# A change to a kernel

A Trainium2 kernel in raw Bass. Each change is traced through the code before it is run; then its result is given, and at the end why.

## The inputs

From the reference program:

~~~python
D_MODEL = 1024
BATCH = 1
SEQ = 256
DEPTH = 4
GRID_W = 64
CTX_LEN = 256
N_MIXERS = 3
EPS = 1e-6
NEG_INF = -1e30
ROPE_BASE = 10000.0
ADA_STD = 0.02
A_HEADS = 16
A_KV_HEADS = 4
A_HEAD_DIM = 64
A_WINDOW = 128
A_BLOCK = 128
A_WIDTH = A_HEADS * A_HEAD_DIM
A_KV_WIDTH = A_KV_HEADS * A_HEAD_DIM
A_IN = 2 * A_WIDTH + 2 * A_KV_WIDTH
B_HEADS = 8
B_NOPE = 128
B_ROPE = 64
B_VDIM = 128
B_Q_RANK = 256
B_KV_RANK = 128
B_BLOCK = 128
B_WIDTH = B_HEADS * B_VDIM
B_IN = B_Q_RANK + B_KV_RANK + B_ROPE + B_WIDTH
C_HEADS = 4
C_QK_DIM = 128
C_V_DIM = 256
C_QK_WIDTH = C_HEADS * C_QK_DIM
C_WIDTH = C_HEADS * C_V_DIM
C_CONV = 5
C_CHUNK = 128
C_IN = 2 * C_QK_WIDTH + 3 * C_WIDTH + 4 * C_HEADS
F_BIAS = 3.0
DEPTH_2 = 1
HEAD_DIM = 64
NSA_HEADS = 8
NSA_KV_GROUPS = 2
SWA_HEADS = 8
SWA_KV_GROUPS = 2
FOX_HEADS = 8
MIX_WIDTH = 8 * HEAD_DIM
N_BRANCH = 3
Q_BLOCK = 128
CMP_LEN = 32
CMP_STRIDE = 16
CMP_HIDDEN = 256
SLC_LEN = 64
SLC_TOPK = 8
NSA_WINDOW = 256
SWA_WINDOW = 128
def setup_inputs(seed=0):
    out = dict(first_inputs(seed))
    for name, value in second_inputs(seed + 1).items():
        if name != "x":
            out[name + "_2"] = value
    return out
def setup_inputs(seed=0):
    import zlib
    import numpy as np
    out = dict(_drawn_inputs(seed))
    spreads = {}
    factors = {'l0_sink': 8.0,
     'l1_g_qa': 3.462,
     'l3_sink': 8.0,
     'norm_mix_2': 3.319,
     'qk_gain_2': 5.247,
     'cmp_pos_2': 4.487,
     'sinks_2': 22.164,
     'conv_b_2': 6.197,
     'norm_ffn_2': 4.503}
    for name, (base, spread) in spreads.items():
        noise = np.random.default_rng([zlib.crc32(name.encode()), seed]).standard_normal(out[name].shape)
        drawn = base * np.exp(spread * noise) if base else spread * noise
        out[name] = jnp.asarray(drawn.astype(out[name].dtype))
    for name, factor in factors.items():
        out[name] = (out[name] * factor).astype(out[name].dtype)
    return out
~~~

## The kernel

This version passes the check below. Parts that the changes do not touch are left out, as marked.

~~~python
import math
from contextlib import ExitStack
from itertools import islice
import numpy as np
import concourse.bass as bass
from concourse import mybir
from concourse.alu_op_type import AluOpType as ALU
ACT = mybir.ActivationFunctionType
AX = mybir.AxisListType
F32 = mybir.dt.float32
F32R = mybir.dt.float32r
BF16 = mybir.dt.bfloat16
D = 1024
EPS = 1e-6
NEG = -1e30
LAT, CTX = (0, 1), (2, 3)
# ... lines 17 to 46 left out
    def add(name, src, cols, ks, rows, pick=None):
        lay = _blocks(cols, ks)
        nb = len(cols) * rows // (128 * ks)
        w[name] = (src, (lambda a, lay=lay, pick=pick: lay(pick(a) if pick else a)), nb, ks * len(cols[0]))
    both = lambda a, b: np.concatenate([_r(a, b), _r(1024 + a, 1024 + b)])
# ... lines 52 to 96 left out
    tok = np.arange(256)
# ... lines 98 to 108 left out
        for lc in range(2):
# ... lines 110 to 191 left out
class Net:
    def __init__(self, nc, ctx, dram):
        self.nc, self.ctx, self.dram, self.w = nc, ctx, dram, dram["w"]
        self.pos = (nc.sbuf_base + 31) // 32 * 32
        self.tensors, self.sems, self.scratches = {}, {}, {}
        self.value, self.fences, self.order = {}, {}, []
        self.ps = ctx.enter_context(nc.psum_tensor("ps", [128, 8, 512], F32))
        self.place()
# ... lines 200 to 211 left out
    def new(self, name, shape, dt=F32):
        return self.at(name, shape, dt, self.here(4 * int(np.prod(shape[1:]))))
# ... lines 214 to 217 left out
    def place(self):
# ... lines 219 to 225 left out
        self.X = self.new("x", [128, 4, D])
        cst, col = self.new("cst", [128, CONST_W]), self.new("col", [128, COL_W])
        self.cst, self.col = cst, col
        self.cc = self.new("cc", [128, 2, 8])
        self.c = {k: cst[:, a:a + m] for k, (a, m) in CONST_AT.items() if a < CONST_W}
        self.v = {k: col[:, a:a + m] for k, (a, m) in COL_AT.items()}
        self.identr = self.new("identr", [128, 128], F32R)
        self.maskb = self.at("maskb", [128, 2, 128], BF16, self.here(512))
        self.identb = self.at("identb", [128, 128], BF16, self.here(256))
# ... lines 235 to 241 stand in the diff
        at = self.here(4 * D)
        self.gt_at = at
        self.gt, self.gtl = self.at("gt_rows", [128, 256], F32, at), self.at("gt_rest", [128, 256], F32R, at)
        self.mod = [self.new(f"mod{i}", [128, 2, 8, 2]) for i in range(2)]
        self.base = self.pos
        self.wm = self.at("wmask", [128, 256], F32, self.base + 114 * 1024)
    def bank(self, b, n=512, dt=F32):
        v = self.ps[:, b, 0:n]
        return v if dt is F32 else v.bitcast(dt)
    def known(self, key):
        if key is None:
# ... lines 253 to 257 left out
        if key[0] in ("w_rounded", "w_rest"):
# ... lines 259 to 262 left out
class Banks:
    def __init__(self):
        self.held, self.freed = [False] * 8, [[] for _ in range(8)]
        self.given, self.n = [0] * 8, 0
    def take(self, pool):
        free = [b for b in pool if not self.held[b]]
# ... lines 269 to 272 left out
    def give(self, b, *keys):
        assert self.held[b]
        self.n += 1
        self.held[b], self.freed[b], self.given[b] = False, list(keys), self.n
class Block:
# ... lines 278 to 284 stand in the diff
def drain(gen):
    for _ in gen:
# ... lines 287 to 325 left out
TRANS = (4, 5)
ATT = (6, 7)
class Steps:
    name = None
    def __init__(self, n, e):
        self.n, self.e, self.W, self.B = n, e, Weights(self), Banks()
        self.dry = isinstance(e, Dry)
        self.count, self.waited, self.at_fence, self.newest = {}, {}, 0, None
        self.dense, self.ahead = DENSE, AHEAD
        self.xtok, self.stage_tok, self.stage_n = {}, [None, None], 0
        self.gt_free, self.gt_tok, self.G_tok = None, [], []
        self.mod_ready, self.mod_last, self.mod_read = {}, {}, None
        self.ctok = [("d_cst",), ("d_col",)]
        self.i_tok = [("begin", "const")]
    def take(self, pool):
        return self.B.take(pool)
    def give(self, b, *keys):
        self.B.give(b, *keys)
    def wait_ge(self, *keys):
        for sem, v in [] if self.dry else self.n.known(list(keys)):
            if self.waited.get(id(sem), 0) < v:
                self.waited[id(sem)] = v
                self.e.wait_ge(sem, v)
    def mark(self, *key):
        sem = self.n.sem(f"{key[0]}_{self.name}")
        self.count[key[0]] = self.count.get(key[0], 0) + 1
        self.n.value[key] = self.newest = (sem, self.count[key[0]])
        return sem, 1
# ... lines 354 to 366 left out
    rows_sq = rows_mean = rows_scale = rows_turn = rows_affine = rows_split = idle
# ... lines 368 to 427 left out
        wait, blocks = [], list(blocks)
# ... lines 429 to 485 left out
        for kp in range(n * g, n * g + n):
# ... lines 487 to 489 left out
        then, wait = [], []
# ... lines 491 to 527 left out
    def turn(p, i, og, post, rows, order=(LAT, CTX), beside=None):
        first, second = order
        half = p.dense_tok(f"l{i}_out", 0, 8, 2, 512, og, singles(first + second), post.evac(0))
# ... lines 531 to 535 left out
        half = p.dense_tok(f"l{i}_out", 4, 8, 2, 512, og, singles(first + second), post.evac(1))
# ... lines 537 to 540 left out
        post.hold = second[1]
        for kp in range(4):
# ... lines 543 to 552 left out
        rows.free = p.fence()
        post.free = [post.free, rows.free]
    def begin_proj(p, first, rows, second=CTX):
        tiles(first, 1)
        for kp in range(4):
# ... lines 558 to 560 left out
    def layer_first(p, base, m):
        r = p.rows_of(0, base, 0, 32, None, 4)
        places = [base + 1024 * k for k in (52, 56, 60, 64, 68, 72, 76, 80, 84, 88, 92, 96, 115, 119, 123)]
# ... lines 564 to 570 stand in the diff
        for t in LAT + CTX:
            drain(upto(mod, 1))
# ... lines 573 to 577 left out
        for kp in range(4):
# ... lines 579 to 591 left out
    def rows_of(p, i, base, kb, tmp, free, nx=2, hf=None):
        at = lambda name, shape, dt, k: p.n.at(f"l{i}_{name}", shape, dt, base + int(k * 1024))
        hT = Parts(at("hTh", [128, 8, 512], F32R, kb), at("hTl", [128, 8, 512], F32R, kb + 16))
        hf = tmp + 4 * nx if hf is None else hf
        mod = p.n.mod[i % 2]
        return Rows(p, i, hT, [at(f"xn{x}", [128, D], F32, tmp + 4 * x) for x in range(nx)],
                    [at(f"hf{x}", [128, 512], F32, hf + 2 * x) for x in range(2)], free, TRANS,
                    lambda k, lc: mod[:, 1, k, lc:lc + 1], lambda k, lc: mod[:, 0, k, lc:lc + 1])
    def plain_rows(p, name, base, kb, tmp, hf, f):
        at = lambda nm, shape, dt, k: p.n.at(f"{name}_{nm}", shape, dt, base + int(k * 1024))
        hT = Parts(at("hTh", [128, 8, 256], F32R, kb), at("hTl", [128, 8, 256], F32R, kb + 8))
# ... lines 603 to 609 stand in the diff
        G = [at(f"G{x}", [128, D], F32, k) for x, k in enumerate((g0, g1))]
        gpost, gth = at("gpost", [128, D], F32, gpost), at("gth", [128, 256], F32R, gth)
        junk, yg = [at(f"junk{x}", [128, 512], F32, junk + 2 * x) for x in range(2)], at("yg", [128, ntiles, D], F32, yg)
        return (G, gpost, gth), Post(p, i, G, yg, junk)
    def layer_gqa(p, i, base, hT, m, mix=None):
# ... lines 615 to 631 left out
        gate, post = p.ends(i, base, 97 if i == 3 else 0, len(m.tiles))
        groups = [(i, "gate")] if i == 3 else [(0, "gate"), (1, 0), (1, 1)]
        rest = m.attention(1, (2, 3), m.Pt[1], m.PT[1], f, 4, 3)
# ... lines 635 to 639 left out
        post.tail, post.tail_steps = both(), 8
# ... lines 641 to 646 left out
        post.free = [m.soft.out, p.gt_free]
        return post
    def layer_mla(p, base, rows):
        hT = rows.hT
# ... lines 651 to 654 left out
        for half in range(2):
# ... lines 656 to 663 left out
        gate, post = p.ends(1, base, 0, len(m.tiles), (80, 84, 96, 100, 92, 104))
        gate = Gate(p, 1, *gate, lambda: m.s_last[3, CTX[-1]])
        post.tail, post.tail_steps = m.attention(f), 6
        p.dense = PAIR
        weave(upto(post.tail, 32), p.ada(PAIR, [(2, 0), (1, "gate"), (2, 1)], gate), 16, 26)
        post.free = [m.s_last[7, CTX[-1]], p.gt_free]
        return m, post
    def layer_mlstm(p, base, rows):
        hT = rows.hT
# ... lines 673 to 693 left out
        gate, post = p.ends(2, base, 0, len(m.tiles), (97, 105, 109, 28, 113, 48))
# ... lines 695 to 697 left out
        gate.free = p.fence()
# ... lines 699 to 701 left out
        lat = m.finish(LAT, f, TRANS)
        p.dense = DENSE
        post.free = f
        return m, post, lat
    def last_out(p, name, x, evac, rows, post=None, mix=None):
        half = p.dense_tok(name, 0, 8, 2, 512, x, [LAT], evac(0))
        if post:
# ... lines 709 to 714 stand in the diff
        rows.norm((0,))
        return half
    def added(p, name, half):
        def evac(t, b, tok):
# ... lines 719 to 725 stand in the diff
        post.hold = 1
        drain(half)
# ... lines 728 to 742 left out
        for kp in range(1, 4):
# ... lines 744 to 753 left out
        m.sq[1] = m.at("sq2", [128, 512], F32, 113)
# ... lines 755 to 769 left out
        rows = p.plain_rows("f", base, 65, 81, 89, p.fence())
        half = p.last_out("m_out", m.acc, lambda half: p.added("m_out", half), rows)
        drain(upto(half, 2))
        for kp in range(4):
# ... lines 774 to 778 left out
        for kp in range(4):
            rows.at((1,), kp)
        hT = rows.hT
# ... lines 782 to 794 left out
        for half in range(2):
# ... lines 796 to 804 left out
        hT, m = p.layer_first(base, m)
        post = p.layer_gqa(0, base, hT, m)
        rows = p.rows_of(1, base, 64, 96, None)
        p.turn(0, m.out_parts(), post, rows)
        m, post = p.layer_mla(base, rows)
        rows = p.rows_of(2, base, 0, 66, None)
        p.turn(1, m.out_parts(), post, rows)
        m, post, lat = p.layer_mlstm(base, rows)
        rows = p.rows_of(3, base, 65, 121, p.fence(), hf=40)
# ... lines 814 to 820 left out
        post = p.layer_gqa(3, base, rows.hT, m, mix)
        rows = p.plain_rows("m", base, 65, 89, 36, None)
        half = p.last_out("l3_out", m.out_parts(), post.evac, rows, post, mix)
        rows = p.second_mix(base, mix, rows, half, post)
        p.second_ffn(base, rows)
class Weights:
    def __init__(self, p):
        self.p, self.order, self.split_n = p, [], 0
        self.rounded = self.done = 0
    def next(self, name, i, ks, cols, raw=False, ahead=AHEAD):
        n, b = self.p.n, Block()
        b.j, b.name, b.i, b.words = len(self.order), name, i, ks * cols
        b.is_raw, b.free = raw, None
# ... lines 834 to 840 left out
        b.ready = [("loaded", b.j)] if raw else [("w_rounded", b.nsplit), ("w_rest", b.nsplit)]
# ... lines 842 to 848 left out
        b.raw, b.ready = t[:].rearrange("p (k n) -> p k n", k=ks), [("d_aside", i)]
# ... lines 850 to 862 left out
class Gate:
    def __init__(self, p, i, G, gpost, gth, free):
        self.p, self.i, self.G, self.gpost, self.gth = p, i, G, gpost, gth
        if not callable(free):
            self.start(free)
        else:
            self.late = free
    def start(self, free):
        self.free, self.late = free, None
# ... lines 872 to 875 left out
    def step(self, x, pool):
# ... lines 877 to 882 left out
        lc, b = (x - 1) // 2, (x - 1) % 2
        bank = p.take(pool)
        p.gt_free, g = ("gate", "spread", i, x), ("gate", "G", i, x)
        p.gate_spread(self, bank, lc, b, p.gt_free, g)
# ... lines 887 to 904 stand in the diff
        b = p.take(self.pool)
        p.rows_turn(self, ts, kp, b)
        for t in ts:
            self.turned[t % len(self.xn)] = ("rows", "turn", i, kp, t)
        tok = ("rows", "turn", i, kp, ts[-1])
# ... lines 910 to 924 stand in the diff
        self.hold, self.a, self.due = None, [None, None], set()
        self.tail, self.tail_steps = None, 0
    def evac(self, half):
        p, i = self.p, self.i
        def f(t, b, tok):
            a, v = ("post", "sq", i, half, t), ("post", "gated", i, half, t)
            p.post_sq(self, a, t, b, half, tok, self.a[t % 2])
            self.a[t % 2] = a
            p.post_gate(self, v, t, b, half, a, list(p.G_tok))
            p.give(b, a, v)
            p.post_mean(self, t, half, a)
            if half:
                p.post_rstd(self, t)
                self.due.add(t)
                if t != self.hold:
                    self.add(t)
# ... lines 941 to 947 stand in the diff
        self.p, self.tag, self.P, self.fence, self.out = p, tag, P, fence, fence
        self.free, self.tok, self.was, self.at = [None] * len(P), {}, {}, {}
# ... lines 950 to 954 left out
    def peak(self, u, b, tok, nh, w, scale, sink=None):
        self.at[u] = b, nh, w, scale, sink
        self.p.soft_peak(self, u, b, nh, w, tok, self.was.get(u - 16))
    def expo(self, u):
        b, nh, w, scale, sink = self.at[u]
# ... lines 960 to 967 left out
    def scale(self, u):
        self.p.soft_scale(self, u, self.at[u][1], self.at[u][2])
        self.tok[u] = self.was[u] = self.key("scaled", u)
        del self.at[u]
# ... lines 972 to 980 left out
class Later:
# ... lines 982 to 1005 left out
        key = (self.i, name, t)
        st = [("stack", "h", *key), ("stack", "l", *key)]
# ... lines 1008 to 1021 left out
    def gated(self, b, tok, k, t, x, oh, ol, s_last):
# ... lines 1023 to 1026 left out
        def rest():
# ... lines 1028 to 1031 left out
class Gqa(Later):
    def __init__(self, p, i, base, last):
        n = p.n
        self.p, self.i, self.last = p, i, last
        self.tiles = LAT if last else LAT + CTX
        self.T = 128 * len(self.tiles)
        kb = (dict(k=0, V=16, q=20, z=36, qs=46, A=54) if last else dict(q=32, k=64, V=80, z=84, qs=100, A=108))
        kb.update(og=44 if last else 114, P=115, PT=123, sink=129, P1=46 if last else 100)
        at = lambda name, shape, dt, k, o=0: n.at(f"l{i}_{name}", shape, dt, base + int((kb[k] + o) * 1024))
        self.qT = at("qT", [128, 16, self.T], F32R, "q")
        self.kT = [at(f"kT{s}", [128, 4, 512], F32R, "k", 8 * x) for x, s in enumerate("hl")]
        self.Vt = at("V", [128, 4, 256], F32, "V")
        self.zT = at("zT", [128, 8, self.T], F32, "z")
        self.qs = [at(f"qs{x}", [128, 1024], F32R, "qs", 4 * x) for x in range(2)]
        self.A = [at(f"ropeA{x}", [128, 512], F32, "A", 2 * x) for x in range(2)]
        self.Bt = at("ropeB", [128, 512], F32, "A", 4)
        self.ogf = [at(f"ogf{x}", [128, 128], F32, "og", 0.5 * x) for x in range(2)]
        self.sink = at("sink", [128, 32], F32, "sink")
        self.Pt = [[at(f"P{x}", [128, 512], F32, "P", 2 * x) for x in range(4)],
                   [at(f"P1{x}", [128, 512], F32, "P1", 2 * x) for x in range(6)]]
        stage = [n.at(f"l{i}_PTs{x}", [128, 512], F32, n.stage_at + 2048 * x) for x in range(2)]
        self.PT = [[at(f"PT{x}", [128, 512], F32, "PT", 2 * x) for x in range(3)] + stage,
                   [at(f"PT1{x}", [128, 512], F32, "PT", 2 * x - 2) for x in range(4)]]
        self.tmp, self.qs_free, self.x = [None, None], [None, None], 0
        self.ktok, self.vtok, self.qtok, self.ztok = {}, {}, {}, {}
        self.later, self.f_tok, self.og_tok = [], [None, None], {}
# ... lines 1058 to 1104 left out
    def attention(self, call, groups, P, PT, fence, lead, lag):
# ... lines 1106 to 1124 left out
        def values(g, j, t, src):
            b = p.take(ATT)
            k, sl = 2 * g + j, slice(t * 128, t * 128 + 128)
# ... lines 1128 to 1133 left out
    def out_parts(self):
        class View:
            def __init__(s, q, off):
                s.q, s.off = q, off
# ... lines 1138 to 1141 left out
        o.tok = self.og_tok
        return o
class Mla(Later):
    tiles, i = LAT + CTX, 1
    def __init__(self, p, base):
        self.p = p
        at = lambda name, shape, dt, kb: p.n.at(f"l1_{name}", shape, dt, base + int(kb * 1024))
        self.zT = at("zT", [128, 8, 512], F32, 0)
        self.pe = at("kpe", [128, 2, 512], F32R, 16)
        self.lat = [at(f"lat{s}", [128, 3, 512], F32R, 20 + 6 * x) for x, s in enumerate("hl")]
        self.qn = [at(f"qn{s}", [128, 8, 512], F32R, 32 + 16 * x) for x, s in enumerate("hl")]
        self.qr = at("qr", [128, 8, 512], F32R, 64)
        self.kn = [at(f"kn{s}", [128, 8, 512], F32R, 80 + 16 * x) for x, s in enumerate("hl")]
        self.Vt = at("V", [128, 4, 1024], F32, 112)
        self.qs = [at(f"qs{x}", [128, 1024], F32R, 108 + 4 * x) for x in range(2)]
        self.A = [at(f"ropeA{x}", [128, 512], F32, 116 + 2 * x) for x in range(2)]
        self.Bt = at("ropeB", [128, 512], F32, 120)
        self.xa = [at(f"xa{x}", [128, 384], F32, 122 + 1.5 * x) for x in range(2)]
        self.lf = [at(f"lf{x}", [128, 384], F32, 125 + 1.5 * x) for x in range(2)]
        self.Pt = [at(f"P{x}", [128, 512], F32, 20 + 2 * x) for x in range(4)]
        self.PT = [at(f"PT{x}", [128, 512], F32, 28 + 2 * x) for x in range(2)]
        self.ogf = [at(f"ogf{x}", [128, 128], F32, 128 + 0.5 * x) for x in range(2)]
        self.tmp, self.qs_free, self.x = [None, None], [None, None], 0
        self.later, self.ztok, self.s_last = [], {}, {}
        self.ptok, self.qtok, self.ktok, self.vtok, self.qrtok = {}, {}, {}, {}, {}
    def latents(self, hT, fence):
# ... lines 1168 to 1174 left out
        def normed(t, b, tok):
# ... lines 1176 to 1187 left out
            def tr():
                s0 = slice(t * 128, t * 128 + 128)
                b = p.take(TRANS)
                tk, f, hl = ("mla", "turn", t), ("mla", "lf", t), ("mla", "lat", t)
# ... lines 1192 to 1224 left out
    def queries(self, fence):
# ... lines 1226 to 1231 left out
        rest = p.dense_ch("l1_uqn", 0, 2, 2, 512, self.qa, 0, 512, self.split_to("qn", self.qn, self.qtok, fence))
# ... lines 1233 to 1246 left out
    def attention(self, fence):
# ... lines 1248 to 1265 left out
        def values(h, t, x):
# ... lines 1267 to 1270 left out
            sl = slice(t * 128, t * 128 + 128)
# ... lines 1272 to 1275 left out
        o.tok = self.og_tok
        return o
class Mlstm(Later):
# ... lines 1279 to 1282 left out
    def __init__(self, p, base):
# ... lines 1284 to 1295 left out
        self.rows = {k: at("r_" + k, [64, 512], F32, 103.5 + 2 * x) for x, k in enumerate(self.ROWS)}
# ... lines 1297 to 1308 left out
        self.hf = [at(f"fhf{x}", [128, 512], F32, 101 + 2 * x) for x in range(2)]
# ... lines 1310 to 1343 left out
        free = {"xp": [None, None], "cu": None}
# ... lines 1345 to 1395 left out
        dtok, at, bank = {}, {}, {}
# ... lines 1397 to 1465 left out
        hf_tok = [None, None]
# ... lines 1467 to 1476 left out
        for kp in range(4):
# ... lines 1478 to 1492 left out
            def __init__(s, pT, x):
                s.pT, s.x = pT, x
# ... lines 1495 to 1499 left out
        o.tok = self.ptok
        return o
class Units:
    def __init__(self, p, P, PT):
        self.p, self.P, self.PT, self.NP, self.NPT = p, P, PT, len(P), len(PT)
        self.p_free, self.pt_free = [None] * self.NP, [None] * self.NPT
        self.u, self.was = 0, {}
# ... lines 1507 to 1511 left out
    def peak(self, q, kh, kl, bias, pool, toks, btok, fence, sink=None, gate=None):
# ... lines 1513 to 1530 left out
    def scale(self, u):
        d = self.at[u]
        self.p.un_scale(self, d)
        d["p"] = self.was[d["u"]] = ("unit", "scaled", d["u"])
# ... lines 1535 to 1547 left out
class Mixers(Later):
    def __init__(self, p, base):
# ... lines 1550 to 1564 left out
        self.sq = [at("sq0", [128, 512], F32, 109), at("sq1", [128, 512], F32, 55.5)]
        P = [at(f"P{x}", [128, 386], F32, 117 + 1.53125 * x) for x in range(6)]
        PT = [n.at(f"m_PT{x}", [128, 384], F32, n.x_ctx + 2048 + 1536 * x) for x in range(4)]
# ... lines 1568 to 1583 left out
        new = lambda name, shape, o: n.at(f"m_{name}", shape, F32, n.x_ctx + o)
# ... lines 1585 to 1609 left out
    def bias(self, kind, fence):
        self.p.mix_bias(self, kind, fence)
    def normed(self, key, ps, nh, tok, fence, gain=None):
# ... lines 1613 to 1617 left out
        scale = lambda: p.norm_scale(self, key, x, nh, gain)
# ... lines 1619 to 1636 left out
        st = [("stack", "h", "m", kind + "k", t), ("stack", "l", "m", kind + "k", t)]
# ... lines 1638 to 1768 left out
    def attend(self, kind, fence, lead):
# ... lines 1770 to 1777 left out
        def peak(u):
# ... lines 1779 to 1781 left out
            if kind == "c":
# ... lines 1783 to 1785 left out
                bias, j = (self.cb[x][:, 0:128], self.cb[x][:, 128:384]), h
            else:
                T = self.BT[kind]
                bias, btok, j = (T[:, h, 128:256], T[:, h, :]), ("d_bias", kind), (h // 4) + 2 * w
# ... lines 1790 to 1848 left out
            def add():
                key = ("merge", "sum", kind, k)
                p.br_add(self, key, kind, k, v, self.a_tok[k])
                self.a_tok[k] = self.g_free[k] = key
# ... lines 1853 to 1861 left out
class Ffn:
    def __init__(self, p, base, f):
        self.p, self.f = p, f
        at = lambda nm, shape, dt, k: p.n.at(f"f_{nm}", shape, dt, base + int(k * 1024))
        self.ff = Parts(at("ffh", [128, 22, 256], F32R, 0), at("ffl", [128, 22, 256], F32R, 22))
        self.xp = [at(f"xp{x}", [128, 258], F32, 97 + 1.0625 * x) for x in range(4)]
        self.y = [at(f"y{x}", [128, 256], F32, 102 + x) for x in range(4)]
        self.ft = [at(f"ft{x}", [128, 256], F32, 106 + x) for x in range(4)]
        self.up = {}
# ... lines 1871 to 1878 left out
        b, tok = self.up.pop(k)
# ... lines 1880 to 1882 left out
    def rest(self, k):
# ... lines 1884 to 1886 left out
class Tensor(Steps):
    name = "pe"
    def mm(p, out, lhsT, rhs, start, stop):
        return p.e.matmul(out, lhsT, rhs, start=start, stop=stop)
    def tr(p, out, a, ident):
        return p.e.transpose(out, a, ident)
    def dense_rows(p, key, c, hT, b, q, t, nk, ks, cols, last):
        out, sl = p.n.bank(b, cols), slice(t * 128, t * 128 + 128)
# ... lines 1895 to 1903 stand in the diff
    def dense_cols(p, key, c, hT, b, k, g, t0, ntok, ks):
# ... lines 1905 to 1914 stand in the diff
        n = p.n
# ... lines 1916 to 1921 left out
    def ada_turn(p, key, mb, s, w, v):
        n, out = p.n, p.n.bank(mb)
        p.wait_ge(v, p.ctok, p.B.freed[mb])
# ... lines 1925 to 1927 left out
    def gate_spread(p, gate, bank, lc, b, tok, g):
        n, i = p.n, gate.i
        p.wait_ge(("gate", "h", i), p.i_tok, p.B.freed[bank])
        for y in range(2):
            j, out = 2 * b + y, n.bank(bank)[:, 256 * y:256 * y + 256]
            sel = n.selr[:, 2 * j + lc:2 * j + lc + 1].to_broadcast([128, 128])
# ... lines 1934 to 1937 left out
    def rows_turn(p, rows, ts, kp, b):
        n, i, w, nx = p.n, rows.i, 128 * len(ts), len(rows.xn)
# ... lines 1940 to 1946 stand in the diff
    def soft_turn(p, soft, tok, u, nb, b):
# ... lines 1948 to 1960 left out
        n, ps, s0 = p.n, p.n.bank(b), slice(t * 128, t * 128 + 128)
# ... lines 1962 to 1994 left out
        ps, s0, ks = p.n.bank(b, nk), slice(t * 128, t * 128 + 128), slice(k0, 512)
# ... lines 1996 to 2009 left out
        for k, (src, key) in enumerate((("u", "u"), ("e", "e"), ("nm", "nm"), ("a", "a"))):
# ... lines 2011 to 2141 left out
    def un_values(p, U, key, ds, V, out, start, stop, vtok, freed):
        for c in range(2):
            for a, d in ds:
                PT = U.PT[d["u"] % U.NPT]
                q0, sl = (0, slice(0, 256)) if c == 0 else (128, slice(256, 384))
# ... lines 2147 to 2154 left out
class Scalar(Steps):
    name = "act"
    def f(p, out, a, func, bias=0.0, scale=1.0, accum=None):
        if func == ACT.Copy:
            return p.e.activation(out, a, func, scale=scale)
        if accum is None:
            return p.e.activation(out, a, func, bias=bias, scale=scale)
        return p.e.activation(out, a, func, bias=bias, scale=scale, accum_out=accum)
    def copy(p, out, a, scale=1.0):
        return p.f(out, a, ACT.Copy, scale=scale)
# ... lines 2165 to 2173 left out
    def condition(p):
        p.wait_ge(("d_cc",))
        p.f(p.n.cu[:], p.n.cc[:], ACT.Tanh, scale=0.5).then_inc(*p.mark("begin", "tanh"))
# ... lines 2177 to 2187 left out
        rows = p.n.dram[f"l{i}_b_ada"][2048:3072].rearrange("(j c) -> j c", j=4)
        p.wait_ge(list(p.gt_tok))
        p.e.dma_start(p.n.gt[2:99:32, :], rows).then_inc(*p.landed("d_gate_bias", i))
# ... lines 2191 to 2206 stand in the diff
        p.f(post.junk[t % 2][:], p.n.bank(b), ACT.Square, accum=ss[:, half:half + 1]).then_inc(*p.mark(*key))
    def out_store(p, t, half, xtok):
        n, sl = p.n, slice(half * 512, half * 512 + 512)
        p.wait_ge(xtok)
        p.e.dma_start(n.dram["out"][0][t * 128:t * 128 + 128, sl], n.X[:, t, sl]).then_inc(*p.landed("d_out", t, half))
    def soft_exp(p, soft, u, b, nh, w, scale, sink, free):
        P, ps = soft.P[u % len(soft.P)], p.n.bank(b, nh * w)
        nm, sm, e = (soft.stat(u, k, nh) for k in range(1, 4))
        p.wait_ge(soft.key("neg", u), free, soft.fence)
        for j in range(nh):
            a = p.f(P[:, j * w:j * w + w], ps[:, j * w:j * w + w], ACT.Exp, bias=nm[:, j:j + 1], scale=scale, accum=sm[:, j:j + 1])
# ... lines 2218 to 2234 left out
    def silu_gate(p, key, v, z, b, T, tok, fence):
        p.wait_ge(tok, fence)
        p.f(z, p.n.bank(b, T), ACT.Tanh, scale=0.5).then_inc(*p.mark(*key))
# ... lines 2238 to 2249 left out
        xa, ps, st = m.xa[x], p.n.bank(b), p.n.st[:, 8 * t:8 * t + 8]
# ... lines 2251 to 2387 left out
        ps = p.n.bank(b).rearrange("p (m t) -> p m t", m=2)
# ... lines 2389 to 2441 left out
class Vector(Steps):
    name = "dve"
    def tt(p, out, a, b, op):
        return p.e.tensor_tensor(out, a, b, op)
    def ts(p, out, a, s1, op0, s2=None, op1=None):
        if op1 is None:
            return p.e.tensor_scalar(out, a, s1, None, op0)
        return p.e.tensor_scalar(out, a, s1, s2, op0, op1)
    def stt(p, out, a, s, b, op0, op1):
        return p.e.scalar_tensor_tensor(out, a, s, b, op0, op1)
    def copy(p, out, a):
        return p.e.tensor_copy(out, a)
    def scan(p, out, d0, d1, init, op0, op1):
        return p.e.tensor_tensor_scan(out, d0, d1, init, op0, op1)
    def condition(p):
# ... lines 2457 to 2459 left out
        p.stt(n.cu[:], n.cu[:], 1.0, n.cc[:], ALU.add, ALU.mult).then_inc(*p.mark("begin", "silu"))
        p.wait_ge(("begin", "silu"))
        p.ts(n.cT[:, :, 0:2].rearrange("p k v -> p v k"), n.cu[:], 0.5, ALU.mult).then_inc(*p.mark("begin", "cT"))
        p.wait_ge(p.ctok)
# ... lines 2464 to 2469 left out
    def w_rest(p, b):
        n, s, w = p.n, b.j % NR, b.words
        p.wait_ge(("w_rounded", b.nsplit))
        p.tt(n.w_l[s][:, 0:w], n.w_raw[s][:, 0:w], n.w_h[s][:, 0:w].bitcast(F32), ALU.subtract).then_inc(n.sem("w_rest"), 1)
    def ada_add(p, t, u, x, i, g, w, mb, tok):
# ... lines 2475 to 2480 left out
        p.wait_ge(tok, p.mod_last.get(i - 2), p.ctok)
# ... lines 2482 to 2484 left out
        p.stt(mod[:, 1], mod[:, 1], 1.0, bc(f"l{i}_g_pre"), ALU.add, ALU.mult).then_inc(*p.mark(*x))
    def gate_split(p, gate, gt_tok):
        p.wait_ge(("gate", "h", gate.i))
        p.tt(p.n.gtl[:], p.n.gt[:], gate.gth[:].bitcast(F32), ALU.subtract).then_inc(*p.mark("gate", "l", gate.i))
    def gate_spread(p, gate, bank, lc, b, tok, key):
        c = slice(b * 512, b * 512 + 512)
# ... lines 2491 to 2510 stand in the diff
        p.tt(post.yg[:, t, c], p.n.bank(b), post.G[t // 2][:, c], ALU.mult).then_inc(*p.mark(*key))
    def post_mean(p, post, t, half, a):
        ss = p.n.pstat[:, 4 * t:4 * t + 4]
        if half == 0:
            p.wait_ge(a)
            p.ts(ss[:, 2:3], ss[:, 0:1], 1.0 / D, ALU.mult, EPS, ALU.add).then_inc(*p.mark("post", "mean", post.i, t, 0))
        else:
# ... lines 2518 to 2526 stand in the diff
        p.e.reduce_max(soft.stat(u, 0, nh), ps if nh == 1 else ps.rearrange("p (h k) -> p h k", h=nh), AX.X).then_inc(
            *p.mark(*soft.key("peak", u)))
    def soft_exp(p, soft, u, b, nh, w, scale, sink, free):
        mx, nm = soft.stat(u, 0, nh), soft.stat(u, 1, nh)
        if sink is None:
            p.wait_ge(soft.key("peak", u))
            p.ts(nm, mx, -scale, ALU.mult).then_inc(*p.mark(*soft.key("neg", u)))
        else:
            p.wait_ge(soft.key("peak", u), sink[2])
            p.stt(nm, mx, -scale, sink[1], ALU.mult, ALU.min).then_inc(*p.mark(*soft.key("neg", u)))
# ... lines 2537 to 2550 left out
    def rope(p, mid, key, src, A, B, t, heads, ready):
# ... lines 2552 to 2559 left out
        p.wait_ge(p.ctok, ready)
# ... lines 2561 to 2565 left out
    def stack_rows(p, high, key, src, tok, qs, qs_free, heads):
        s3 = src.rearrange("p (h d) -> p h d", h=heads)
        q = qs.rearrange("p (h two d) -> p h two d", two=2, d=64)
        p.wait_ge(high)
# ... lines 2570 to 2592 left out
        xa, ps, st = m.xa[x], p.n.bank(b), p.n.st[:, 8 * t:8 * t + 8]
# ... lines 2594 to 2603 left out
    def mla_lat(p, m, f, key, x, b, s0, tok, lf_free, fence):
        l3, high = m.lf[x][:].rearrange("p (k t) -> p k t", k=3), ("mla", "high", f[2])
# ... lines 2606 to 2612 left out
    def ml_gate_in(p, m, b, tok, fence):
        r, ps, bias = m.rows, p.n.bank(b), p.n.v["l2_b_gate"]
# ... lines 2615 to 2708 left out
    def ml_masked(p, m, x, d, c, t, fence):
        D = m.Dt[x]
# ... lines 2711 to 2771 left out
    def fin_rows(p, m, t):
        s = p.n.st[:, 16 * t:16 * t + 16]
        for h in range(4):
            sl = slice(h * 256, h * 256 + 256)
# ... lines 2776 to 2778 left out
    def fin_split(p, m, key, pair, kp, tok, fence):
        (ph, pl), sl, high = m.pT[pair], slice(2 * kp, 2 * kp + 2), ("fin", "high", pair[0], kp)
        fv = m.hf[kp % 2][:].rearrange("p (k t) -> p k t", k=2)
# ... lines 2782 to 2797 left out
    def norm_total(p, m, key, x, nh, a, qs_free, tmp, fence):
        st, sq = m.small[:, 64 + 16 * x:64 + 16 * x + 16], m.sq[x][:, 0:nh * 64]
# ... lines 2800 to 2804 left out
        st, kn = m.small[:, 64 + 16 * x:64 + 16 * x + 16], m.kn[x][:, 0:nh * 64].rearrange("p (h d) -> p h d", d=64)
# ... lines 2806 to 2973 left out
    def mix_split(p, m, a, key, kind, i, b, tok):
        o, ps = m.q[kind], p.n.bank(b).rearrange("p (m t) -> p m t", m=2)
        p.wait_ge(a)
        p.tt(o[:, 4 + i:6 + i, :], ps, o[:, i:i + 2, :].bitcast(F32), ALU.subtract).then_inc(*p.mark(*key))
    def br_gate(p, m, key, kind, k, b, tok):
        tm = m.tm[0 if kind == "c" else 1][:, k, :]
        p.wait_ge(tok, ("merge", "tanh", kind, k))
        p.stt(tm, tm, 1.0, p.n.bank(b, 256), ALU.add, ALU.mult).then_inc(*p.mark(*key))
# ... lines 2982 to 2985 left out
    def br_low(p, m, key, k, fence):
        p.wait_ge(("merge", "high", k), fence)
        p.stt(m.acc.l[:, k, :], m.tm[0][:, k, :], 0.5, m.acc.h[:, k, :].bitcast(F32), ALU.mult, ALU.subtract).then_inc(*p.mark(*key))
    def add_rows(p, key, t, b, half, tok, xtok):
        X = p.n.X[:, t, half * 512:half * 512 + 512]
        p.wait_ge(tok, xtok)
        p.tt(X, p.n.bank(b), X, ALU.add).then_inc(*p.mark(*key))
# ... lines 2993 to 2996 left out
    def ff_conv(p, m, k):
        i, w, cb = k % 4, p.n.v["f_conv_w"], p.n.v["f_conv_b"]
        y, xp = m.y[i], m.xp[i]
        p.wait_ge(("ffn", "in", k), ("ffn", "ft", k - 4) if k > 3 else None, p.ctok, m.f)
        p.ts(y[:], xp[:, 0:256], w[:, 3 * k:3 * k + 1], ALU.mult, cb[:, k:k + 1], ALU.add).then_inc(*p.mark("ffn", "tap", k, 0))
        p.wait_ge(("ffn", "tap", k, 0))
        p.stt(y[:], xp[:, 1:257], w[:, 3 * k + 1:3 * k + 2], y[:], ALU.mult, ALU.add).then_inc(*p.mark("ffn", "tap", k, 1))
        p.wait_ge(("ffn", "tap", k, 1))
        p.stt(y[:], xp[:, 2:258], w[:, 3 * k + 2:3 * k + 3], y[:], ALU.mult, ALU.add).then_inc(*p.mark("ffn", "conv", k))
# ... lines 3006 to 3009 left out
    def ff_low(p, m, k):
        p.wait_ge(("ffn", "high", k), m.f)
        p.tt(m.ff.l[:, k, :], m.ft[k % 4][:], m.ff.h[:, k, :].bitcast(F32), ALU.subtract).then_inc(*p.mark("ffn", "low", k))
class Pool(Steps):
    name = "pool"
    def power(p, out, key, tok):
        p.wait_ge(tok, ("begin", "half"))
        p.e.tensor_tensor(out, out, p.n.phalf[0:out.shape[0], 0:out.shape[-1]], ALU.pow).then_inc(*p.mark(*key))
# ... lines 3018 to 3024 stand in the diff
        p.e.tensor_tensor(ss[:, 3:4], ss[:, 2:3], p.n.phalf[:, 0:1], ALU.pow).then_inc(*p.mark("post", "rstd", post.i, t))
    def mla_norm(p, m, key, t, x, b, tok, tmp, fence):
        p.power(p.n.st[:, 8 * t + 2:8 * t + 4], ("mla", "rstd", t), ("mla", "mean", t))
    def ml_masked(p, m, x, d, c, t, fence):
        if c < 3:
            h4 = lambda ap: ap.rearrange("p (h s) -> p h s", h=4)
            e = m.col[:, 4 + t, d, :].unsqueeze(2).to_broadcast([128, 4, 128])
            p.wait_ge(("lstm", "kt", t), m.ctok, fence, ("lstm", "ke", x - 1) if x else None)
            p.e.tensor_tensor(h4(m.kE(d, c)), h4(m.kt[:, t, :]), e, ALU.mult).then_inc(*p.mark("lstm", "ke", x))
    def rows_rstd4(p, m, t):
        p.power(p.n.st[:, 16 * t + 4:16 * t + 8], ("fin", "rstd", t), ("fin", "mean", t))
# ... lines 3036 to 3049 left out
class Sync(Steps):
# ... lines 3051 to 3054 left out
    def begin_loads(p, blocks):
        n = p.n
        for x, b in enumerate(blocks):
# ... lines 3058 to 3060 left out
            if x < 4:
                src = n.dram["x"] if x < 2 else n.dram["ctx"]
                src = src.rearrange("a t d -> (a t) d")[(x % 2) * 128:(x % 2) * 128 + 128, :]
                p.e.dma_start(n.X[:, x, :], src).then_inc(*p.landed("d_x", x))
# ... lines 3065 to 3104 left out
def lay_out(nc, inputs):
    arrays, dram, w = {}, {}, {}
    def add(name, a):
        a = np.ascontiguousarray(a)
        arrays[f"in_{name}"] = a
        return nc.dram_tensor(f"in_{name}", a.shape, mybir.dt.from_np(a.dtype), kind="ExternalInput").ap()
# ... lines 3111 to 3118 left out
    dram["out"] = nc.dram_tensor("out_0", (1, 256, D), F32, kind="ExternalOutput").ap()
# ... lines 3120 to 3128 left out
~~~

## The check

Each version is built for the chip and then run in the instruction-level simulator with its race detector on. The run must end, and the outputs must be finite and agree with the reference within bounds. A version can fail by a data race, a semaphore race, a deadlock, NaN or inf, wrong values, a read of memory that it has not written, or a refusal by the build. The simulator fills memory that was never written with NaN and refuses most reads of bytes that still belong to an earlier tile.

## Change 1, to the kernel above

~~~diff
--- before.py
+++ after.py
@@ -235,7 +235,7 @@
         self.selr = self.new("selr", [128, 8], F32R)
         self.phalf = self.new("phalf", [128, 8])
         self.epst = self.new("eps", [128, 1])
-        self.st, self.mstat, self.pstat = self.new("st", [128, 128]), self.new("mstat", [128, 8]), self.new("pstat", [128, 16])
+        self.st, self.mstat, self.pstat = self.new("st", [128, 128]), self.new("mstat", [128, 16]), self.new("pstat", [128, 16])
         self.cT, self.cu = self.new("cT", [128, 8, 32]), self.new("cu", [128, 2, 8])
         self.stage_at = self.pos
         self.stage = [self.new(f"stage{i}", [128, 512]) for i in range(2)]
@@ -278,7 +278,7 @@
     pass
 class Parts:
     def __init__(self, h, l):
-        self.h, self.l, self.tok = h, l, {}
+        self.h, self.l, self.tok, self.high = h, l, {}, {}
 class Dry:
     def __getattr__(self, name):
         return lambda *a, **k: self
@@ -564,7 +564,7 @@
         blocks, late = [p.W.aside("l0_ada", x, 2, 512, at) for x, at in enumerate(places)], []
         p.begin_loads(blocks)
         for x in range(4):
-            p.xtok[x] = ("d_x", x)
+            p.xtok[x] = [("d_x", x), ("d_x", x)]
         mod = p.ada(ATT, [(0, kp) for kp in range(4)], blocks=blocks, late=late)
         kv = m.kv(r.hT, p.i_tok, [LAT + CTX])
         p.ahead = 0
@@ -603,7 +603,7 @@
         xn = [at(f"xn{x}", [128, D], F32, tmp + 4 * x) for x in range(2)]
         hf = [at(f"hf{x}", [128, 512], F32, hf + 2 * x) for x in range(2)]
         g = p.n.v[f"{name}_norm"]
-        return Rows(p, name, hT, xn, hf, f, TRANS, lambda k, lc: g[:, k:k + 1], lambda k, lc: 0.0)
+        return Rows(p, name, hT, xn, hf, f, TRANS, lambda k, lc: g[:, k:k + 1])
     def ends(p, i, base, kb, ntiles, at_kb=None):
         at = lambda name, shape, dt, k: p.n.at(f"l{i}_{name}", shape, dt, base + int(k * 1024))
         g0, g1, gpost, gth, junk, yg = at_kb or (kb, kb + 4, kb + 8, kb + 12, kb + 12, kb + 16)
@@ -709,6 +709,8 @@
             p.end_with(post, rows, half)
             mix.bias("b", mix.b_free)
         drain(half)
+        for t in () if post else LAT:
+            rows.square(t, 0)
         half = p.dense_tok(name, 4, 8, 2, 512, x, singles(LAT), evac(1))
         tiles(half, 1)
         p.W.split_to(len(p.W.order) + 1, len(p.W.order) + 1)
@@ -719,7 +721,7 @@
             key = ("x", name, half, t)
             p.add_rows(key, t, b, half, tok, p.xtok[t])
             p.give(b, key)
-            p.xtok[t] = [key] if half == 0 else [p.xtok[t], key]
+            p.xtok[t] = [key, p.xtok[t][1]] if half == 0 else [p.xtok[t][0], key]
         return evac
     def second_mix(p, base, m, rows, half, post):
         m.hT = rows.hT
@@ -887,18 +889,26 @@
         p.G_tok.append(g)
         p.give(bank, g)
 class Rows:
-    def __init__(self, p, i, hT, xn, hf, free, pool, scale, bias):
+    def __init__(self, p, i, hT, xn, hf, free, pool, scale, bias=None):
         self.p, self.i, self.hT, self.xn, self.hf, self.free, self.pool = p, i, hT, xn, hf, free, pool
-        self.scale, self.bias = scale, bias
-        self.hf_tok, self.x = [None] * len(hf), 0
+        self.scale, self.shifted, self.bias = scale, bias is not None, bias or (lambda k, lc: 0.0)
+        self.hf_tok, self.x, self.squared = [None] * len(hf), 0, set()
         self.turned = [None] * len(xn)
     def norm(self, ts):
         p = self.p
         for t in ts:
             x = t % len(self.xn)
-            p.rows_sq(self, t, x, p.xtok[t], self.turned[x])
+            for half in range(2):
+                self.square(t, half)
+            self.squared.clear()
             p.rows_mean(self, t)
-            p.rows_scale(self, t, x)
+            for part in range(2):
+                p.rows_scale(self, t, x, part)
+    def square(self, t, half):
+        if (t, half) not in self.squared:
+            self.squared.add((t, half))
+            x = t % len(self.xn)
+            self.p.rows_sq(self, t, x, half, self.p.xtok[t][half], self.turned[x])
     def at(self, ts, kp):
         p, i, w = self.p, self.i, 128 * len(ts)
         sl, lc = slice(ts[0] * 128, ts[0] * 128 + w), ts[0] // 2
@@ -910,15 +920,15 @@
         x = self.x % len(self.hf)
         self.x += 1
         ready = p.mod_ready[i, kp] if (i, kp) in p.mod_ready else p.ctok
-        v, hl = ("rows", "affine", i, kp, ts[0]), ("rows", "rest", i, kp, ts[0])
-        p.rows_affine(self, v, kp, lc, b, w, x, tok, ready, self.hf_tok[x])
-        p.give(b, v)
-        p.rows_split(self, hl, kp, ts[0], w, sl, x, v)
+        high, hl = ("rows", "high", i, kp, ts[0]), ("rows", "rest", i, kp, ts[0])
+        p.rows_affine(self, high, kp, lc, b, w, sl, tok, ready)
+        p.rows_split(self, high, hl, kp, lc, b, w, sl, x, tok, ready, self.hf_tok[x])
+        p.give(b, high, hl)
         self.hf_tok[x] = hl
         for k in (2 * kp, 2 * kp + 1):
             for t in ts:
-                self.hT.tok[k, t] = hl
-        p.mod_read = p.mod_last[i] = v
+                self.hT.tok[k, t], self.hT.high[k, t] = hl, high
+        p.mod_read = p.mod_last[i] = [high, hl]
 class Post:
     def __init__(self, p, i, G, yg, junk):
         self.p, self.i, self.G, self.yg, self.junk, self.free = p, i, G, yg, junk, None
@@ -941,7 +951,7 @@
         return f
     def add(self, t):
         self.due.remove(t)
-        self.p.xtok[t] = ("x", "post", self.i, t)
+        self.p.xtok[t] = [("x", "post", self.i, t, half) for half in range(2)]
         self.p.post_add(self, t)
 class Soft:
     def __init__(self, p, tag, P, fence):
@@ -1895,9 +1905,10 @@
         for s in range(ks):
             k = q * ks + s
             hh, hl, end = hT.h[:, k, sl], hT.l[:, k, sl], k == nk - 1
-            p.wait_ge(c.ready, hT.tok[k, t], p.B.freed[b] if k == 0 else None)
+            p.wait_ge(c.ready, hT.high.get((k, t), hT.tok[k, t]), p.B.freed[b] if k == 0 else None)
             p.mm(out, hh, c.h[:, s], k == 0, False)
             p.mm(out, hh, c.l[:, s], False, False)
+            p.wait_ge(hT.tok[k, t])
             m = p.mm(out, hl, c.h[:, s], False, end)
             if s == ks - 1 and (last or end):
                 m.then_inc(*p.mark(*key))
@@ -1905,10 +1916,12 @@
         out = p.n.bank(b, ntok)
         wh, wl = c.h[:, k, g * 128:g * 128 + 128], c.l[:, k, g * 128:g * 128 + 128]
         hh, hl = hT.h[:, k, t0:t0 + ntok], hT.l[:, k, t0:t0 + ntok]
-        p.wait_ge(c.ready, [hT.tok[k, t] for t in range(t0 // 128, (t0 + ntok) // 128)], p.B.freed[b] if k == 0 else None)
+        ts = range(t0 // 128, (t0 + ntok) // 128)
+        p.wait_ge(c.ready, [hT.high.get((k, t), hT.tok[k, t]) for t in ts], p.B.freed[b] if k == 0 else None)
         p.mm(out, wh, hh, k == 0, False)
-        p.mm(out, wh, hl, False, False)
-        m = p.mm(out, wl, hh, False, k == ks - 1)
+        p.mm(out, wl, hh, False, False)
+        p.wait_ge([hT.tok[k, t] for t in ts])
+        m = p.mm(out, wh, hl, False, k == ks - 1)
         if k == ks - 1:
             m.then_inc(*p.mark(*key))
     def ada_mm(p, key, c, bank, r, ks, w):
@@ -1940,7 +1953,7 @@
         for s in range(2):
             for a, t in enumerate(ts):
                 k, o = 2 * kp + s, s * w + a * 128
-                p.wait_ge(("rows", "xn", i, t), p.ctok, p.B.freed[b])
+                p.wait_ge(("rows", "xn", i, t, min(kp, 1)), p.ctok, p.B.freed[b])
                 m = p.tr(n.bank(b)[:, o:o + 128], rows.xn[t % nx][:, k * 128:k * 128 + 128], n.c["ident"])
                 if s == 1:
                     m.then_inc(*p.mark("rows", "turn", i, kp, t))
@@ -2191,16 +2204,16 @@
     def gate_split(p, gate, gt_tok):
         p.wait_ge(gt_tok, gate.free)
         p.copy(gate.gth[:], p.n.gt[:]).then_inc(*p.mark("gate", "h", gate.i))
-    def rows_sq(p, rows, t, x, xtok, turned):
+    def rows_sq(p, rows, t, x, half, xtok, turned):
+        c, s = slice(half * 512, half * 512 + 512), p.n.mstat[:, 4 * t + half:4 * t + half + 1]
         p.wait_ge(xtok, rows.free, turned)
-        p.f(rows.xn[x][:], p.n.X[:, t, :], ACT.Square, accum=p.n.mstat[:, 2 * t:2 * t + 1]).then_inc(*p.mark("rows", "sq", rows.i, t))
-    def rows_affine(p, rows, key, kp, lc, b, w, x, tok, ready, hf_tok):
-        f = rows.hf[x]
-        p.wait_ge(tok, ready, hf_tok, rows.free)
+        p.f(rows.xn[x][:, c], p.n.X[:, t, c], ACT.Square, scale=1.0 / 32, accum=s).then_inc(*p.mark("rows", "sq", rows.i, t, half))
+    def rows_affine(p, rows, high, kp, lc, b, w, sl, tok, ready):
+        p.wait_ge(tok, ready, rows.free)
         for s in range(2):
             k = 2 * kp + s
-            a = p.f(f[:, s * w:s * w + w], p.n.bank(b)[:, s * w:s * w + w], ACT.Identity, scale=rows.scale(k, lc), bias=rows.bias(k, lc))
-        a.then_inc(*p.mark(*key))
+            a = p.f(rows.hT.h[:, k, sl], p.n.bank(b)[:, s * w:s * w + w], ACT.Identity, scale=rows.scale(k, lc), bias=rows.bias(k, lc))
+        a.then_inc(*p.mark(*high))
     def post_sq(p, post, key, t, b, half, tok, prev):
         ss = p.n.pstat[:, 4 * t:4 * t + 4]
         p.wait_ge(tok, post.free, prev)
@@ -2491,20 +2504,33 @@
         p.wait_ge(tok, ("d_gpost", gate.i), gate.free)
         p.tt(gate.G[lc][:, c], p.n.bank(bank), gate.gpost[:, c], ALU.mult).then_inc(*p.mark(*key))
     def rows_mean(p, rows, t):
-        s = p.n.mstat[:, 2 * t:2 * t + 2]
-        p.wait_ge(("rows", "sq", rows.i, t))
-        p.ts(s[:, 1:2], s[:, 0:1], 1.0 / D, ALU.mult, EPS, ALU.add).then_inc(*p.mark("rows", "mean", rows.i, t))
-    def rows_scale(p, rows, t, x):
+        s = p.n.mstat[:, 4 * t:4 * t + 3]
+        p.wait_ge([("rows", "sq", rows.i, t, half) for half in range(2)])
+        p.stt(s[:, 2:3], s[:, 0:1], EPS, s[:, 1:2], ALU.add, ALU.add).then_inc(*p.mark("rows", "mean", rows.i, t))
+    def rows_scale(p, rows, t, x, part):
+        c = slice(256 * part, 256 + 768 * part)
         p.wait_ge(("rows", "rstd", rows.i, t))
-        p.ts(rows.xn[x][:], p.n.X[:, t, :], p.n.mstat[:, 2 * t + 1:2 * t + 2], ALU.mult).then_inc(*p.mark("rows", "xn", rows.i, t))
-    def rows_split(p, rows, key, kp, t0, w, sl, x, tok):
-        hT, k = rows.hT, slice(2 * kp, 2 * kp + 2)
-        fv = rows.hf[x][:, 0:2 * w].rearrange("p (k t) -> p k t", k=2)
-        high = ("rows", "high", rows.i, kp, t0)
-        p.wait_ge(tok, rows.free)
-        p.copy(hT.h[:, k, sl], fv).then_inc(*p.mark(*high))
-        p.wait_ge(high)
-        p.tt(hT.l[:, k, sl], fv, hT.h[:, k, sl].bitcast(F32), ALU.subtract).then_inc(*p.mark(*key))
+        p.ts(rows.xn[x][:, c], p.n.X[:, t, c], p.n.mstat[:, 4 * t + 2:4 * t + 3], ALU.mult).then_inc(*p.mark("rows", "xn", rows.i, t, part))
+    def rows_split(p, rows, high, key, kp, lc, b, w, sl, x, tok, ready, hf_tok):
+        hT, ps, f = rows.hT, p.n.bank(b), rows.hf[x]
+        part = lambda s: slice(s * w, s * w + w)
+        if rows.shifted:
+            full = ("rows", "full", *key[2:])
+            p.wait_ge(tok, ready, hf_tok, rows.free)
+            for s in range(2):
+                k = 2 * kp + s
+                v = p.ts(f[:, part(s)], ps[:, part(s)], rows.scale(k, lc), ALU.mult, rows.bias(k, lc), ALU.add)
+            v.then_inc(*p.mark(*full))
+            k = slice(2 * kp, 2 * kp + 2)
+            p.wait_ge(full, high)
+            fv = f[:, 0:2 * w].rearrange("p (k t) -> p k t", k=2)
+            p.tt(hT.l[:, k, sl], fv, hT.h[:, k, sl].bitcast(F32), ALU.subtract).then_inc(*p.mark(*key))
+        else:
+            p.wait_ge(tok, ready, high, rows.free)
+            for s in range(2):
+                k = 2 * kp + s
+                v = p.stt(hT.l[:, k, sl], ps[:, part(s)], rows.scale(k, lc), hT.h[:, k, sl].bitcast(F32), ALU.mult, ALU.subtract)
+            v.then_inc(*p.mark(*key))
     def post_gate(p, post, key, t, b, half, a, G_tok):
         c = slice(half * 512, half * 512 + 512)
         p.wait_ge(a, G_tok, post.free)
@@ -2518,9 +2544,11 @@
             p.wait_ge(a, ("post", "mean", post.i, t, 0))
             p.stt(ss[:, 2:3], ss[:, 1:2], 1.0 / D, ss[:, 2:3], ALU.mult, ALU.add).then_inc(*p.mark("post", "mean", post.i, t, 1))
     def post_add(p, post, t):
-        X = p.n.X[:, t, :]
         p.wait_ge(("post", "rstd", post.i, t), ("post", "gated", post.i, 1, t))
-        p.stt(X, post.yg[:, t, :], p.n.pstat[:, 4 * t + 3:4 * t + 4], X, ALU.mult, ALU.add).then_inc(*p.mark("x", "post", post.i, t))
+        for half in range(2):
+            c = slice(half * 512, half * 512 + 512)
+            X = p.n.X[:, t, c]
+            p.stt(X, post.yg[:, t, c], p.n.pstat[:, 4 * t + 3:4 * t + 4], X, ALU.mult, ALU.add).then_inc(*p.mark("x", "post", post.i, t, half))
     def soft_peak(p, soft, u, b, nh, w, tok, was):
         ps = p.n.bank(b, nh * w)
         p.wait_ge(tok, was)
@@ -3018,7 +3046,7 @@
     def condition(p):
         p.e.memset(p.n.phalf[:], -0.5).then_inc(*p.mark("begin", "half"))
     def rows_mean(p, rows, t):
-        p.power(p.n.mstat[:, 2 * t + 1:2 * t + 2], ("rows", "rstd", rows.i, t), ("rows", "mean", rows.i, t))
+        p.power(p.n.mstat[:, 4 * t + 2:4 * t + 3], ("rows", "rstd", rows.i, t), ("rows", "mean", rows.i, t))
     def post_rstd(p, post, t):
         ss = p.n.pstat[:, 4 * t:4 * t + 4]
         p.wait_ge(("post", "mean", post.i, t, 1), ("begin", "half"))
~~~

### Trace

1. Hunks in order.
   - `mstat` grows from 8 to 16 columns.
   - `Parts` gains `high`.
   - `xtok[x]` becomes a pair.
   - `plain_rows` passes no bias.
   - `last_out` squares half 0 early when there is no `post`.
   - `added` updates one member of the pair.
   - `Rows` gains `shifted`, `squared` and `square`; `norm` works by halves and parts; `at` gives the bank with `high, hl`.
   - `Post.add` makes a two-key token.
   - `dense_rows` and `dense_cols` wait for high first, then for rest.
   - `rows_turn` waits on part `min(kp, 1)`.
   - ACT `rows_sq` is halved, and ACT `rows_affine` writes `hT.h` from PSUM.
   - DVE `rows_mean`, `rows_scale`, `rows_split` and `post_add` are rewritten.
   - Pool `rows_mean` uses column `4 * t + 2`.

2. `mstat` indices. For t=0 the columns are 0, 1 for the squares and 2 for mean and rstd. For t=2 they are 8, 9, 10, and for t=3 they are 12, 13, 14. The highest, 14, is below 16. The growth is 32 bytes per partition. Column `4t+2` is written by DVE, then raised to a power in place by Pool after `("rows", "mean", ...)`, then read after `("rows", "rstd", ...)`. All three sides name the same column.

3. Arithmetic of the mean. Scale 1/32 inside Square gives x²/1024, and D is 1024. `stt(s[2], s[0], EPS, s[1], add, add)` is s0 + EPS + s1. This equals the old mean plus EPS, and the 1/D factor is not lost.

4. Do the parts of `xn` cover the row? Part 0 is slice(0, 256) and part 1 is slice(256, 1024). `rows_turn` at kp=0 reads k=0 and 1, columns 0 to 255, and waits for part 0. At kp=1 it reads 256 to 511, and at kp=3 it reads 768 to 1023, both with part 1. `min(kp, 1)` matches the split. The write of `xn` by `rows_scale` follows the junk write of Square through sq, mean and rstd.

5. Halved X tokens. `post_add` writes columns 0 to 511 and marks half 0, then 512 to 1023 and marks half 1. `square(t, half)` reads exactly its half and waits for `xtok[t][half]`. `rows_scale` reads the whole row, but mean waits for both squares, so both X writes have landed. In `added`, half 0 replaces member 0 and half 1 replaces member 1. `add_rows` and `out_store` take the whole list, and `wait_ge` already receives nested lists.

6. Early squares and the set. For "f", `last_out` issues square(0,0) and square(1,0), then `norm((0,))` issues only (0,1) and calls `self.squared.clear()`. That removes (1,0) too, so `norm((1,))` squares (1,0) again.
   Is the second write to `xn[1]` and column 4 ordered after the first? Its own waits are `xtok[1][0]`, `rows.free` and `turned[1]` = None, none of which is the first square. If an affine for tile 0 comes between, it waits for a turn of tile 0, which follows xn, rstd, mean and sq(0,1). That last one has a higher count on the same ACT semaphore than the first sq(1,0). The body that would show this, lines 774 to 778, is left out. The value itself is unchanged, since X half 0 of tile 1 is unchanged. A possible same-engine overlap remains, not provable here.
   Does half 0 of `xn[1]`, at 85 to 87 KiB, overlap what the second half's matmuls read (`m.acc`)? The placement is left out.

7. Matmul regrouping. In `dense_cols` the first matmul at k=0 keeps start, and the stop flag and the increment move with the last product, wh times hl. The three products are the same. In `dense_rows` the added wait stands before the one read of `hl`. `.high.get((k, t), hT.tok[k, t])` needs `high` on the operand. `Parts` supplies it, while the construction of `o` in `out_parts` is left out. The start of each group still clears its bank first, as the accumulation rule needs.

8. Operand legality. ACT writing F32R from PSUM with [P,1] scale and bias is an SBUF write, and ACT already writes F32R in `gate_split`. DVE `ts` has one PSUM tensor and two fp32 pointer scalars. DVE `stt` in the unshifted branch has one PSUM tensor and one SBUF tensor, so only one tensor comes from PSUM. The PSUM input limit is respected.

9. Values of the low part. Unshifted: ps·g − h, which is the residual. Shifted: f = ps·scale + bias on DVE, minus the ACT-rounded h. A last-bit difference between the engines only enters the low part, so the sum h + l still represents f.

10. Accesses to the PSUM bank in `at`. The old order was one ACT read of bank b (`rows_affine`), then `give(b, v)`; DVE read only `rows.hf`. Now both engines read it.
    Take i=0, kp=0, ts=(0,1), w=256. ACT issues `p.wait_ge(tok, ready, rows.free)` and then reads columns 0 to 255 and 256 to 511 of bank b. DVE, with `rows.shifted` true, issues `p.wait_ge(tok, ready, hf_tok, rows.free)` and then reads the same columns of the same bank, on all 128 partitions. `tok` is the PE turn, and `ready` is the modulation or constants. `hf_tok` is None on the first trip and an earlier `rest` key later.
    Does any of these name this trip's `high`? No. `high` is waited for only by `p.wait_ge(full, high)`, after both DVE reads. ACT waits for nothing from DVE's trip either. Both become ready on the same turn token and overlap.

11. Is that ordered by something else? On a middle trip, kp=2, `hf_tok` is the rest of an earlier kp, so it is older than this bank's ACT read. On the last, kp=3, the picture is the same. The unshifted branch does wait: `p.wait_ge(tok, ready, high, rows.free)` comes before its PSUM read, so "m" and "f" rows are serial. Layers 0 to 3 go through `rows_of`, which passes a bias lambda, so they take the open branch.
    The Trainium skill's PSUM page says that ScalarE and VectorE accesses to one bank and quadrant at once raise `PSUM_COLLISION`, reads against reads included, with wrong data for the readers. The kernel's own `post_gate` fits this: it waits for `a`, the ACT square of the same bank, although it uses nothing that the square writes.

12. Release of the bank. `p.give(b, high, hl)` covers both readers: `hl` on DVE follows its PSUM reads. `mod_last` lists both, so overwriting `mod` is covered too. No new cycle appears: ACT high needs only the turn, and DVE rest needs high.

13. Weighing. The numbers, indices and matmul flags hold. The repeated square of tile 1 is at most a possible overlap, late in the kernel. The pair of unordered reads of one PSUM bank by ACT and DVE occurs from layer 0's first `at`, and its overlap is the expected schedule. The forecast is a PSUM bank conflict there. The remaining doubt is whether the check counts two reads of a bank as a conflict.

Verdict before the run: it fails with a data race (chance of passing: 40 in 100).

### Result

The version failed with a data race.

~~~text
PsumBankConflict: PSUM bank conflict (core 0): Activation READ(ps) and the earlier DVE READ(ps) both use PSUM bank 4, partitions 0-31, and nothing orders them: the earlier instruction is DVE instruction #26 and engine Activation is only synchronized with DVE instructions through #24.
Prior Instruction I-3912 : DVE TensorScalarPtr out=[dt.float32@l0_hf0_127_set+256:[[512, 128], [1, 256]]] in=[dt.float32@ps_set+2304:[[4096, 128], [1, 256]], dt.float32@mod0_86_set+18:[[32, 128], [1, 1]], dt.float32@mod0_86_set+2:[[32, 128], [1, 1]]] op0=AluOpType.mult reverse0=False op1=AluOpType.add reverse1=False apply_transpose=False is_tensor_scalar_addr=False is_scalar_tensor_tensor=False is_tensor_tensor_scan=False negate_second_output=False  update:S[rows_dve]++1
Current Instruction I-1131 : ACT Activation wait:S[ada_dve]>=3 out=[dt.float32r@l0_hTh_121_set:[[4096, 128], [1, 256]]] in=[dt.float32@ps_set+2048:[[4096, 128], [1, 256]], dt.float32@mod0_86_set:[[32, 128], [1, 1]], dt.float32@mod0_86_set+16:[[32, 128], [1, 1]], 0] func=ActivationFunctionType.Identity 
~~~

## Trying a fix

Step 10 found it: bank 4 is `at`'s, DVE #26 is the second `p.ts` of `rows_split`'s shifted branch (columns 256 to 511, into `l0_hf0`), and the ACT Identity into `l0_hTh` knows DVE only through #24. The repair must put `high` before the DVE reads, as the unshifted branch does.

~~~diff
--- before.py
+++ after.py
@@ -2517,5 +2517,5 @@
         if rows.shifted:
             full = ("rows", "full", *key[2:])
-            p.wait_ge(tok, ready, hf_tok, rows.free)
+            p.wait_ge(tok, ready, hf_tok, high, rows.free)
             for s in range(2):
                 k = 2 * kp + s
~~~

ACT marks `high` on its second read of the bank, so both DVE reads now follow both ACT reads; `give(b, high, hl)` still covers the release. No cycle is added, because DVE already waited for `high` just after those two reads. The remaining risk is the repeated square of tile 1 after `self.squared.clear()`, which is likely ordered by the affines of tile 0, and whatever the left-out readers of the new tokens do. Chance of passing: 80 in 100.

The patched version passed the check.

The run confirms the fix in the simulator's check; the patched version was not run on a chip. The patch cures the fault: `high` now precedes both DVE reads of the bank. It gives up only their overlap with ACT's reads. The try's "must" was too strict: letting ACT's two reads wait for `full` would also order the two engines' reads. `p.wait_ge(full, high)` now names `high` a second time. `self.squared.clear()` still drops tile 1's early square; that tile 0's affines order a repeat was a guess at left-out lines.

## Why change 1 failed

The rule is the PSUM page's: accesses of ScalarE and VectorE to one bank and quadrant must be ordered, two reads and disjoint columns included. Before the change ACT alone read the bank in `at`, and DVE read `rows.hf` after ACT's token `v`. A chip would be harmed if the reads overlap (not run): `PSUM_COLLISION`, and mostly wrong data for the readers.

The trace in hindsight. The forecast was right. Step 10 decided it, and step 11 closed off the other waits.

Step 10's "one ACT read of bank b" is false: the old `rows_affine` looped `for s in range(2)`, so there were two reads. Step 12's "ACT high needs only the turn" is false: the wait is `p.wait_ge(tok, ready, rows.free)`. Step 10's "`hf_tok` is None on the first trip" is short by one: `rows_of` makes two `hf` buffers and `at` alternates between them, so it is None on the first two trips. None of the three affects the finding.

The doubt in step 13 is settled: the check counts two reads. Step 6's repeated square of tile 1 rests on left-out lines. The patch leaves `norm` and `square` alone, so the patched version keeps whatever they do, and the check accepted it; the chip is not settled by that. Step 7's `high` on the `out_parts` object also rested on left-out lines; the pass settles that for the simulator.

To carry over. When a change lets a second of TensorE, ScalarE and VectorE access the same PSUM bank and quadrant, look for a wait, direct or through other waits, that puts one engine's access after the other's; a token joined afterwards, disjoint columns, or both being reads does not order them.
